# A change to a kernel

A Trainium2 kernel in raw Bass. Each change is traced through the code before it is run; then its result is given, and at the end why.

## The inputs

From the reference program:

~~~python
D_MODEL = 2048
BATCH = 1
SEQ = 256
DEPTH = 1
HEAD_DIM = 128
A_Q_HEADS = 8
A_KV_HEADS = 2
A_WINDOW = 128
A_BLOCK = 128
B_HEADS = 8
GRID_W = 64
B_WIN_R = 8
B_WIN_C = 16
B_QBLK_R = 8
B_QBLK_C = 16
D_FF = 5632
MACARON_W = 0.5
RMS_EPS = 1e-6
NEG_INF = -1e30
A_Q_W = A_Q_HEADS * HEAD_DIM
A_KV_W = A_KV_HEADS * HEAD_DIM
B_W = B_HEADS * HEAD_DIM
IN_PROJ_W = A_Q_W + 2 * A_KV_W + 3 * B_W + 2 * D_MODEL
kernel_name = "hybrid_window_gqa_natten2d_macaron"
_drawn_inputs = setup_inputs
def setup_inputs(seed: int = 0) -> dict:
    key = jax.random.key(seed)
    ks = jax.random.split(key, 20)
    f32 = jnp.float32
    def w(k, shape, fan_in):
        return jax.random.normal(k, shape, f32) * (fan_in ** -0.5)
    def gain(k):
        return 1.0 + 0.05 * jax.random.normal(k, (DEPTH, D_MODEL), f32)
    return {
        "x": jax.random.normal(ks[0], (BATCH, SEQ, D_MODEL), f32),
        "ffn1_pre_g": gain(ks[1]),
        "ffn1_w_in": w(ks[2], (DEPTH, D_MODEL, 2 * D_FF), D_MODEL),
        "ffn1_w_out": w(ks[3], (DEPTH, D_FF, D_MODEL), D_FF),
        "ffn1_post_g": gain(ks[4]),
        "mix_pre_g": gain(ks[5]),
        "w_in": w(ks[6], (DEPTH, D_MODEL, IN_PROJ_W), D_MODEL),
        "b_gate": 0.01 * jax.random.normal(ks[7], (DEPTH, 2 * D_MODEL), f32),
        "sink_a": jax.random.normal(ks[8], (DEPTH, A_Q_HEADS), f32),
        "rpb_b": 0.02 * jax.random.normal(ks[9], (DEPTH, B_HEADS, 2 * B_WIN_R - 1, 2 * B_WIN_C - 1), f32),
        "w_up_a": w(ks[10], (DEPTH, A_Q_W, D_MODEL), A_Q_W),
        "w_up_b": w(ks[11], (DEPTH, B_W, D_MODEL), B_W),
        "w_out": w(ks[12], (DEPTH, D_MODEL, D_MODEL), D_MODEL),
        "mix_post_g": gain(ks[13]),
        "ffn2_pre_g": gain(ks[14]),
        "ffn2_w_in": w(ks[15], (DEPTH, D_MODEL, 2 * D_FF), D_MODEL),
        "ffn2_w_out": w(ks[16], (DEPTH, D_FF, D_MODEL), D_FF),
        "ffn2_post_g": gain(ks[17]),
    }
def setup_inputs(seed=0):
    import zlib
    import numpy as np
    out = dict(_drawn_inputs(seed))
    spreads = {}
    factors = {'b_gate': 8.0, 'rpb_b': 6.602, 'ffn2_post_g': 3.582}
    for name, (base, spread) in spreads.items():
        noise = np.random.default_rng([zlib.crc32(name.encode()), seed]).standard_normal(out[name].shape)
        drawn = base * np.exp(spread * noise) if base else spread * noise
        out[name] = __import__('jax').numpy.asarray(drawn.astype(out[name].dtype))
    for name, factor in factors.items():
        out[name] = (out[name] * factor).astype(out[name].dtype)
    return out
~~~

## The kernel

This version passes the check below. Parts that the changes do not touch are left out, as marked.

~~~python
import concourse.bass as bass
from concourse import mybir
import numpy as np
F32 = mybir.dt.float32
F32R = mybir.dt.float32r
ALU = mybir.AluOpType
ACT = mybir.ActivationFunctionType
AX = mybir.AxisListType
P = 128
SEQ = 256
TT = SEQ // P
D = 2048
DC = D // P
DFF = 5632
FC = DFF // P
NB = 512
QK_BLOCKS = 9
GATE_BLOCKS = 2 * D // NB
A_Q, A_KV, B_H = 8, 2, 8
HD = 128
SCALE = HD ** -0.5
GRID_W, ROWS = 64, SEQ // 64
RPB_C = 31
RPB_USED = 2 * ROWS - 1
PADW = 2 * GRID_W - 1
# ... lines 26 to 32 stand in the diff
FFN_IN_BLOCKS = 2 * DFF // NB
OUT_BLOCKS = D // NB
C_F1IN = 0
C_F1OUT = C_F1IN + FFN_IN_BLOCKS * DC
C_QKV = C_F1OUT + OUT_BLOCKS * FC
C_GATE = C_QKV + QK_BLOCKS * DC
C_UP = C_GATE + GATE_BLOCKS * DC
C_WOUT = C_UP + OUT_BLOCKS * 2 * A_Q
C_F2IN = C_WOUT + OUT_BLOCKS * DC
C_F2OUT = C_F2IN + FFN_IN_BLOCKS * DC
C_END = C_F2OUT + OUT_BLOCKS * FC
B_F1IN = 0
B_F1OUT = B_F1IN + FFN_IN_BLOCKS
B_QKV = B_F1OUT + OUT_BLOCKS
B_GATE = B_QKV + QK_BLOCKS
B_UP = B_GATE + GATE_BLOCKS
B_WOUT = B_UP + 2 * OUT_BLOCKS
B_F2IN = B_WOUT + OUT_BLOCKS
B_F2OUT = B_F2IN + FFN_IN_BLOCKS
B_END = B_F2OUT + OUT_BLOCKS
M_F1 = 0
M_MIX = FFN_IN_BLOCKS // 2
M_F2 = M_MIX + OUT_BLOCKS
QK_HEADS = [(0, 4), (4, 4), (8, 2), (10, 4), (14, 4), (18, 4), (22, 4)]
SLOPES = [2.0 ** (-8.0 * (i + 1) / A_Q) for i in range(A_Q)]
def freed_before(b):
    return b // 2 * TT
def chunks_through(b):
    for first_b, first_c, chunks in ((B_F2OUT, C_F2OUT, FC), (B_F2IN, C_F2IN, DC), (B_WOUT, C_WOUT, DC), (B_UP, C_UP, 8),
# ... lines 62 to 67 stand in the diff
    from contextlib import ExitStack
    ctx = ExitStack()
    with ctx:
        at = [((nc.sbuf_base + 31) // 32) * 32]
        def place(name, shape, dt, offset=None):
            size = int(np.prod(shape[1:])) * 4
            if offset is None:
                size = -(-size // 32) * 32
                offset = at[0]
                at[0] += size
            return nc.alloc_sbuf_tensor_at(name, shape, dt, offset=offset), offset
        h, _ = place("h", [P, TT, D], F32)
        XH, _ = place("XH", [P, DC, SEQ], F32R)
        XL, o_xl = place("XL", [P, DC, SEQ], F32R)
        MH, o_m = place("MH", [P, FC, SEQ], F32R)
        ML, _ = place("ML", [P, FC, SEQ], F32R)
        raw, _ = place("raw", [P, RAW, 2, NB], F32)
        WH, _ = place("WH", [P, WS, NB], F32R)
        WL, _ = place("WL", [P, WS, NB], F32R)
        tmp, o_tmp = place("tmp", [P, TT, NB], F32)
        YL, o_yl = place("YL", [P, 8, 2, SEQ], F32R)
        ident, _ = place("ident", [P, P], F32)
        gainT, _ = place("gainT", [P, 3 * DC], F32)
        sink, _ = place("sink", [P, A_Q], F32)
        ssq, _ = place("ssq", [P, 6, TT, OUT_BLOCKS], F32)
        ms, _ = place("ms", [P, 6, TT], F32)
        rstd, _ = place("rstd", [P, 6, TT], F32)
        neghalf, _ = place("neghalf", [P, TT], F32)
        smax, _ = place("smax", [P, 16, TT], F32)
        nmax, _ = place("nmax", [P, 16, TT], F32)
        psum_, _ = place("psum_", [P, 16, TT], F32)
        esink, _ = place("esink", [P, 16, TT], F32)
        rinv, _ = place("rinv", [P, 16, TT], F32)
        fg, _ = place("fg", [P, TT, D], F32, o_yl)
        gp_ffn, _ = place("gp_ffn", [P, D], F32, o_xl)
        o = o_m
        QT, _ = place("QT", [P, 26, SEQ], F32, o); o += 26 * SEQ * 4
        V, _ = place("V", [P, TT, 10 * HD], F32, o); o += TT * 10 * HD * 4
        o_gates = o
        gates, _ = place("gates", [P, TT, 2 * D], F32, o); o += TT * 2 * D * 4
        biasB, _ = place("biasB", [P, B_H, TT, SEQ], F32, o)
        YH, _ = place("YH", [P, 8, 2, SEQ], F32R, o); o += 8 * 2 * SEQ * 4
        distA, _ = place("distA", [P, TT, SEQ], F32, o); o += TT * SEQ * 4
        o_mask = o
# ... lines 112 to 117 stand in the diff
        rpad, _ = place("rpad", [B_H * RPB_USED, PADW], F32, o_yl)
        xT, _ = place("xT", [P, DC, SEQ], F32, o_yl)
        gainsT, _ = place("gainsT", [P, 3 * DC], F32, o_tmp)
# ... lines 121 to 126 stand in the diff
        x_landed = [sem(f"x_landed{i}") for i in range(OUT_BLOCKS)]
        raw_landed = [sem(f"raw_landed{i}") for i in range(RAW)]
        gain_landed, sink_landed, post_gain_landed, gate_bias_landed, masks_landed = map(
            sem, ["gain_landed", "sink_landed", "post_gain_landed", "gate_bias_landed", "masks_landed"])
        rpb_landed = [sem("rpb_landed0"), sem("rpb_landed1")]
        ident_ready, consts_ready, gain_ready, bias_ready = map(
# ... lines 133 to 138 stand in the diff
        m_ready, mt_turned, mt_hi, mt_lo = map(sem, ["m_ready", "mt_turned", "mt_hi", "mt_lo"])
        qt_turned, qt_act, qt_dve = map(sem, ["qt_turned", "qt_act", "qt_dve"])
        scores_done, logits_ready, nmax_ready, exp_ready, prob_ready = map(
            sem, ["scores_done", "logits_ready", "nmax_ready", "exp_ready", "prob_ready"])
# ... lines 143 to 153 left out
        def _(sp):
# ... lines 155 to 161 left out
            def ffn(c_in, c_out, wi, wo, begun=0):
                if begun:
                    load(c_in + begun, wi[(begun - DC) * P:, :], 2 * DC - begun, DFF)
                    load(c_in + 2 * DC, wi, DC, NB)
                else:
                    load(c_in, wi, DC, 0)
                with sp.Fori(1 if begun else 0, DFF // NB - 1) as i:
                    load(c_in + DC, wi, DC, i * NB + DFF, i * (2 * DC))
                    load(c_in + 2 * DC, wi, DC, i * NB + NB, i * (2 * DC))
                load(c_out - DC, wi, DC, 2 * DFF - NB)
                for b in range(OUT_BLOCKS):
                    load(c_out + b * FC, wo, FC, b * NB)
# ... lines 174 to 189 left out
                load(C_UP + u * 16 + 8, UPB, 8, u * NB)
# ... lines 191 to 199 stand in the diff
        def _(pool):
            pool.memset(ident[:, :], 0.0).then_inc(ident_ready, 1)
            pool.wait_ge(ident_ready, 1)
            pool.affine_select(out=ident[:, :], in_=ident[:, :], compare_op=ALU.not_equal, fill=1.0, base=0,
                               pattern=[[-1, P]], channel_multiplier=1).then_inc(ident_ready, 1)
# ... lines 205 to 212 stand in the diff
            pool.wait_ge(pad_zeroed, 1)
            for hd in range(B_H):
                pool.dma_start(rpad[hd * RPB_USED:(hd + 1) * RPB_USED, GRID_W - 16:GRID_W - 16 + RPB_C],
                               rpb_b[0, hd, 8 - ROWS:7 + ROWS, :]).then_inc(pad_landed, 16)
            pool.wait_ge(pad_landed, 16 * B_H)
            for hd in range(B_H):
                pool.wait_ge(chunk_done, RPB_FIRST + hd * RPB_EVERY)
                rows = slice(hd * RPB_USED, (hd + 1) * RPB_USED)
                pool.dma_start(rscr[:].rearrange("(a c b) -> a c b", c=GRID_W, b=PADW)[rows],
                               rpad[rows, :].unsqueeze(1).broadcast_to([RPB_USED, GRID_W, PADW])).then_inc(pad_stored, 16)
# ... lines 223 to 268 stand in the diff
                if count >= TT:
# ... lines 270 to 276 stand in the diff
                act.activation(tmp[:, t, :], h[:, t, j * NB:(j + 1) * NB], ACT.Square,
# ... lines 278 to 284 stand in the diff
                                   scale=rstd[:, norm, t:t + 1]).then_inc(acc_freed[b % 2], 1)
            def turned_hi(j, dst, first, di=0):
# ... lines 287 to 290 left out
            def out_squares(b, norm, j):
                act.wait_ge(chunk_done, chunks_through(b))
                for t in range(TT):
# ... lines 294 to 313 stand in the diff
                            h_square(0, c // TT + 1, c % TT)
                        if c == 14:
                            silu_gate(b_in, m0, norm)
                    for c in range(DC):
                        split_hi(c_in + 2 * DC + c)
                        if c == 14:
                            turned_hi(m0, MH, 0)
                with act.Fori(1 if n == 0 else 0, DFF // NB - 1) as i:
                    for c in range(DC):
                        split_hi(c_in + DC + c, i * (2 * DC))
                        if c == 8:
                            silu_gate(b_in, m0, norm, i)
                    for c in range(DC):
                        split_hi(c_in + 2 * DC + c, i * (2 * DC))
                        if c == 14:
                            turned_hi(m0, MH, i * 4, i)
                last = DFF // NB - 1
                for c in range(DC):
                    split_hi(c_out - DC + c)
                    if c == 8:
                        silu_gate(b_out - 2, m0 + last, norm)
                for b in range(OUT_BLOCKS):
                    for c in range(FC):
                        split_hi(c_out + b * FC + c)
                        if b == 0 and c == 14:
                            turned_hi(m0 + last, MH, 4 * last)
                        if b and c == 8:
                            out_squares(b_out + b - 1, norm + 1, b - 1)
# ... lines 342 to 367 left out
            def sigmoids(u):
                for side in range(2):
                    b = B_GATE + side * OUT_BLOCKS + u
                    act.wait_ge(acc_freed[b % 2], freed_before(b) + TT)
                    for t in range(TT):
                        g = gates[:, t, side * D + u * NB:side * D + (u + 1) * NB]
                        act.activation(g, g, ACT.Sigmoid).then_inc(sig_ready, 1)
# ... lines 375 to 384 stand in the diff
                    if c == 12 and b - 1 < len(QK_HEADS):
# ... lines 386 to 407 left out
            for b in range(OUT_BLOCKS):
                for c in range(DC):
                    split_hi(C_WOUT + b * DC + c)
                    if b and c == 8:
# ... lines 412 to 421 stand in the diff
            def done(ins):
                steps[0] += 1
                ins.then_inc(dve_step, 1)
# ... lines 425 to 459 stand in the diff
                                             op0=ALU.mult, op1=ALU.mult).then_inc(acc_freed[b % 2], 1)
            def turned_lo(j, hi, lo, first, di=0):
                for t in range(TT):
                    dve.wait_ge(mt_hi, TT * j + t + 1 + TT * di)
                    dve.tensor_tensor(lo[:, bass.ds(first, 4), t * P:(t + 1) * P],
# ... lines 465 to 495 stand in the diff
                            dve.wait_ge(squares_ready, TT * OUT_BLOCKS)
                            mean_square(0)
# ... lines 498 to 515 left out
                for b in range(OUT_BLOCKS):
                    for c in range(FC):
                        split_lo(c_out + b * FC + c)
                        if b == 0 and c == 8:
                            gate_times_up(b_out - 1, norm)
# ... lines 521 to 532 stand in the diff
                    a, r = acc[:, 2 * (b % 2) + t, :], rstd[:, 2, t:t + 1]
                    if q in (0, 1, 3, 4):
                        dve.tensor_scalar(tmp[:, t, :], a, r, SCALE, ALU.mult, ALU.mult).then_inc(acc_freed[b % 2], 1)
                    elif q in (5, 6):
                        dve.tensor_scalar(tmp[:, t, :], a, r, None, ALU.mult).then_inc(acc_freed[b % 2], 1)
                    elif q == 2:
                        half = A_KV * HD
                        dve.tensor_scalar(tmp[:, t, 0:half], a[:, 0:half], r, None, ALU.mult)
                        dve.tensor_scalar(V[:, t, 0:half], a[:, half:2 * half], r, None, ALU.mult).then_inc(acc_freed[b % 2], 1)
                    else:
                        v0 = A_KV * HD + (q - 7) * NB
                        dve.tensor_scalar(V[:, t, v0:v0 + NB], a, r, None, ALU.mult).then_inc(acc_freed[b % 2], 1)
            def mask_bias(hd):
                dve.wait_ge(masks_landed, 32)
                dve.wait_ge(rpb_landed[hd % 2], 16 * ROWS * (hd // 2 + 1))
                dve.tensor_tensor(biasB[:, hd, :, :], biasB[:, hd, :, :], maskB[:, :, :], ALU.add).then_inc(bias_ready, 1)
            def copy_qt(q, first, k):
                dve.wait_ge(qt_turned, q + 1)
                dve.tensor_copy(QT[:, first:first + k, P:2 * P],
                                tp[:, 3, 0:k * P].rearrange("p (a b) -> p a b", a=k)).then_inc(qt_dve, 1)
# ... lines 553 to 599 left out
            def mix_b(u):
# ... lines 601 to 607 left out
                for t in range(TT):
                    g = gates[:, t, D + u * NB:D + (u + 1) * NB]
                    dve.tensor_tensor(tmp[:, t, :], tmp[:, t, :], g, ALU.add).then_inc(m_ready, 1)
# ... lines 611 to 620 stand in the diff
                    if c == 8:
# ... lines 622 to 634 stand in the diff
                        split_y_lo(2 * g - 1, g - 1, 0)
# ... lines 636 to 662 left out
            for b in range(OUT_BLOCKS):
                for c in range(DC):
# ... lines 665 to 668 left out
                        mix_b(OUT_BLOCKS - 1)
# ... lines 670 to 712 stand in the diff
                    for a in range(4):
# ... lines 714 to 720 stand in the diff
                    for c in range(DC):
                        chunk(c_in + DC + c, b, XH[:, c, :], XL[:, c, :], c == 0, c == DC - 1, i * (2 * DC))
                    b = b_in + 2
                    acc_free(b, i)
                    for c in range(DC):
                        if c == 5:
                            pe.wait_ge(acc_freed[(b - 1) % 2], freed_before(b - 1) + TT + 2 * i)
                            turn_m(m0, i)
                        chunk(c_in + 2 * DC + c, b, XH[:, c, :], XL[:, c, :], c == 0, c == DC - 1, i * (2 * DC))
                last = DFF // NB - 1
                b = b_out - 1
# ... lines 732 to 738 stand in the diff
                        if j == 0 and c == 0:
                            pe.wait_ge(mt_lo, 1 + TT * (m0 + last))
                        if j == 0 and c == 5:
                            pe.wait_ge(acc_freed[(b - 1) % 2], freed_before(b - 1) + TT)
                            turn_m(m0 + last)
# ... lines 744 to 749 stand in the diff
# ... lines 750 to 752 left out
                for t in range(TT):
                    for a in range(k):
                        tr = pe.transpose(tp[:, 2 + t, a * P:(a + 1) * P], tmp[:, t, a * P:(a + 1) * P], ident[:, :])
# ... lines 756 to 775 left out
            def weighted_values(n, v0):
# ... lines 777 to 782 left out
                for kt in range(TT):
                    mm = pe.matmul(tp[:, 2, 0:SEQ], V[:, kt, v0:v0 + HD], probT[:, kt, :], start=kt == 0, stop=kt == TT - 1)
                mm.then_inc(y_done, 1)
            pe.wait_ge(ident_ready, 2)
# ... lines 787 to 794 stand in the diff
# ... lines 795 to 812 left out
            for u in range(OUT_BLOCKS):
                for side in range(2):
                    b = B_UP + 2 * u + side
                    acc_free(b)
                    for c in range(8):
# ... lines 818 to 821 left out
                        if u and side == 0 and c == 5:
# ... lines 823 to 829 stand in the diff
# ... lines 830 to 834 left out
# ... lines 835 to 841 stand in the diff
    t = np.arange(SEQ)
# ... lines 843 to 864 left out
~~~

## The check

Each version is built for the chip and then run in the instruction-level simulator with its race detector on. The run must end, and the outputs must be finite and agree with the reference within bounds. A version can fail by a data race, a semaphore race, a deadlock, NaN or inf, wrong values, a read of memory that it has not written, or a refusal by the build. The simulator fills memory that was never written with NaN and refuses most reads of bytes that still belong to an earlier tile.

## Change 1, to the kernel above

~~~diff
--- before.py
+++ after.py
@@ -26,7 +26,8 @@
 EPS = 1e-6
 RAW = 4
 WS = 8
-AHEAD = WS - 1
+SKEW = 8
+UNITS = 24
 RPB_FIRST = 32
 RPB_EVERY = 36
 WARM = 16
@@ -62,6 +63,16 @@
                                      (B_QKV, C_QKV, DC), (B_F1OUT, C_F1OUT, FC), (B_F1IN, C_F1IN, DC)):
         if b >= first_b:
             return first_c + (b - first_b + 1) * chunks
+def in_second_ring(c):
+    return any(n - WS <= c < n or n + WS <= c < n + 2 * WS for n in (C_QKV, C_F2IN))
+def slots_of(c):
+    return 2 * WS if any(n - WS <= c < n + 2 * WS for n in (C_QKV, C_F2IN)) else WS
+def roots_through(norm, t=0):
+    return norm + norm // 2 + 1 + (t if norm % 2 else 0)
+def unit_tile(u):
+    if u < 2 * SKEW:
+        return u % SKEW, range(u // SKEW, u // SKEW + 1)
+    return u - SKEW, range(TT)
 def layer_kernel(nc, x, ffn1_pre_g, ffn1_w_in, ffn1_w_out, ffn1_post_g, mix_pre_g, w_in, b_gate,
                  sink_a, rpb_b, w_up_a, w_up_b, w_out, mix_post_g, ffn2_pre_g, ffn2_w_in,
                  ffn2_w_out, ffn2_post_g, alibi_dist, natten_mask, x_turned, pre_gains, out):
@@ -112,6 +123,8 @@
         maskB, _ = place("maskB", [P, TT, SEQ], F32, o); o += TT * SEQ * 4
         assert o == o_m + 2 * FC * SEQ * 4
         gp_mix, _ = place("gp_mix", [P, D], F32, o_gates)
+        EH, _ = place("EH", [P, WS, NB], F32R, o_m)
+        EL, _ = place("EL", [P, WS, NB], F32R, o_m + FC * SEQ * 4)
         prob = [place("prob_b", [P, TT, SEQ], F32, o_tmp)[0],
                 place("prob_a", [P, TT, SEQ], F32, o_mask)[0]]
         probT, _ = place("probT", [P, TT, SEQ], F32, o_tmp + TT * SEQ * 4)
@@ -121,6 +134,15 @@
         rscr = nc.dram_tensor("rpb_padded", [B_H * RPB_USED * GRID_W * PADW], F32)
         acc = ctx.enter_context(nc.psum_tensor("acc", [P, 4, NB], F32))
         tp = ctx.enter_context(nc.psum_tensor("tp", [P, 4, NB], F32))
+        def weight_hi(c):
+            return (EH if in_second_ring(c) else WH)[:, c % WS, :]
+        def weight_lo(c):
+            return (EL if in_second_ring(c) else WL)[:, c % WS, :]
+        def turned(u):
+            return tp[:, u % 4, 0:len(unit_tile(u)[1]) * P]
+        def unit_of(x, u):
+            c, tiles = unit_tile(u)
+            return x[:, c, tiles[0] * P:(tiles[-1] + 1) * P]
         def sem(name):
             return ctx.enter_context(nc.semaphore(name))
         xT_landed = [sem(f"xT_landed{i}") for i in range(OUT_BLOCKS)]
@@ -133,6 +155,7 @@
             sem, ["ident_ready", "consts_ready", "gain_ready", "bias_ready"])
         pad_zeroed, pad_landed, pad_stored = map(sem, ["pad_zeroed", "pad_landed", "pad_stored"])
         hi_ready, lo_ready, chunk_done = sem("hi_ready"), sem("lo_ready"), sem("chunk_done")
+        half_done = sem("half_done")
         acc_freed = [sem("acc_freed0"), sem("acc_freed1")]
         h_ready, xt_turned, xt_hi, xt_lo = map(sem, ["h_ready", "xt_turned", "xt_hi", "xt_lo"])
         squares_ready, ms_ready, rstd_ready = map(sem, ["squares_ready", "ms_ready", "rstd_ready"])
@@ -191,9 +214,9 @@
             for b in range(OUT_BLOCKS):
                 load(C_WOUT + b * DC, WOUT, DC, b * NB)
             ffn(C_F2IN, C_F2OUT, W2I, W2O)
-            for j in range(OUT_BLOCKS):
-                for t in range(TT):
-                    sp.wait_ge(h_ready, 2 * TT * OUT_BLOCKS + TT * j + t + 1)
+            for t in range(TT):
+                for j in range(OUT_BLOCKS):
+                    sp.wait_ge(h_ready, (2 * TT + t) * OUT_BLOCKS + j + 1)
                     sp.dma_start(out_tiles[:, t, j * NB:(j + 1) * NB], h[:, t, j * NB:(j + 1) * NB]).then_inc(stored, 16)
             sp.wait_ge(stored, 16 * TT * OUT_BLOCKS)
         @block.gpsimd
@@ -205,8 +228,11 @@
             pool.dma_start(sink[:, :], sink_a.broadcast_to([P, A_Q])).then_inc(sink_landed, 16)
             def inverse_root(n):
                 pool.wait_ge(consts_ready, 1)
-                pool.wait_ge(ms_ready, n + 1)
+                pool.wait_ge(ms_ready, roots_through(n))
                 pool.tensor_tensor(rstd[:, n, :], ms[:, n, :], neghalf[:, :], ALU.pow).then_inc(rstd_ready, 1)
+            def inverse_root_of(n, t):
+                pool.wait_ge(ms_ready, roots_through(n, t))
+                pool.tensor_tensor(rstd[:, n, t:t + 1], ms[:, n, t:t + 1], neghalf[:, t:t + 1], ALU.pow).then_inc(rstd_ready, 1)
             inverse_root(0)
             pool.wait_ge(xt_lo, DC)
             pool.memset(rpad[:, :], 0.0).then_inc(pad_zeroed, 1)
@@ -223,46 +249,51 @@
             pool.wait_ge(pad_stored, 16 * B_H)
             pool.wait_ge(chunk_done, C_F1OUT)
             pool.dma_start(gp_ffn[:, :], ffn1_post_g.broadcast_to([P, D])).then_inc(post_gain_landed, 16)
+            for t in range(TT):
+                inverse_root_of(1, t)
             pool.wait_ge(chunk_done, C_QKV)
             pool.dma_start(distA[:, :, :], alibi_dist.rearrange("(t p) k -> p t k", p=P)).then_inc(masks_landed, 16)
             pool.dma_start(maskB[:, :, :], natten_mask.rearrange("(t p) k -> p t k", p=P)).then_inc(masks_landed, 16)
-            inverse_root(1)
             inverse_root(2)
             for hd in range(B_H):
-                pool.wait_ge(chunk_done, C_QKV + hd * DC + 12)
                 for r in range(ROWS):
+                    pool.wait_ge(chunk_done, C_QKV + hd * DC + 12 + 4 * r)
                     half = slice((r % 2) * GRID_W, (r % 2 + 1) * GRID_W)
                     first = (hd * RPB_USED + ROWS - 1 - r) * GRID_W * PADW + GRID_W - 1
                     src = bass.AP(rscr, first, [[PADW - 1, GRID_W], [GRID_W * PADW, ROWS], [1, GRID_W]])
                     dst = biasB[half, hd, r // 2, :].rearrange("p (a b) -> p a b", a=ROWS)
                     pool.dma_start(dst, src).then_inc(rpb_landed[hd % 2], 16)
-                pool.wait_ge(chunk_done, C_QKV + hd * DC + DC + 4)
-                if hd:
-                    pool.wait_ge(gate_bias_landed, 16 * TT * hd)
-                cols = slice(hd * NB, (hd + 1) * NB)
+            for b in range(GATE_BLOCKS):
+                pool.wait_ge(chunk_done, C_GATE + b * DC + 2)
+                if b:
+                    pool.wait_ge(gate_bias_landed, 16 * TT * b)
+                cols = slice(b * NB, (b + 1) * NB)
                 for t in range(TT):
                     pool.dma_start(gates[:, t, cols], b_gate[:, cols].broadcast_to([P, NB])).then_inc(gate_bias_landed, 16)
             pool.wait_ge(m_ready, TT * OUT_BLOCKS)
             pool.dma_start(gp_mix[:, :], mix_post_g.broadcast_to([P, D])).then_inc(post_gain_landed, 16)
-            inverse_root(3)
+            for t in range(TT):
+                inverse_root_of(3, t)
             inverse_root(4)
             pool.wait_ge(chunk_done, C_F2OUT)
             pool.dma_start(gp_ffn[:, :], ffn2_post_g.broadcast_to([P, D])).then_inc(post_gain_landed, 16)
-            inverse_root(5)
+            for t in range(TT):
+                inverse_root_of(5, t)
         @block.scalar
         def _(act):
             def split_hi(c, more=0):
                 if c % 2 == 0:
                     act.wait_ge(raw_landed[c // 2 % RAW], 16 * (c // 2 // RAW + 1) + more * (16 // (2 * RAW)))
                 if c >= WS:
-                    act.wait_ge(chunk_done, c - WS + 1 + more)
-                act.activation(WH[:, c % WS, :], raw[:, c // 2 % RAW, c % 2, :], ACT.Copy).then_inc(hi_ready, 1)
-            def normed_hi(n, c):
-                if n:
-                    act.wait_ge(xt_turned, DC * (n - 1) + c + 1)
-                else:
-                    act.wait_ge(xT_landed[c // 4], 16)
-                act.activation(XH[:, c, :], tp[:, c % 4, 0:SEQ] if n else xT[:, c, :], ACT.Copy,
+                    act.wait_ge(chunk_done, c - slots_of(c) + 1 + more)
+                act.activation(weight_hi(c), raw[:, c // 2 % RAW, c % 2, :], ACT.Copy).then_inc(hi_ready, 1)
+            def first_hi(c):
+                act.wait_ge(xT_landed[c // 4], 16)
+                act.activation(XH[:, c, :], xT[:, c, :], ACT.Copy, scale=gainT[:, c:c + 1]).then_inc(xt_hi, 1)
+            def normed_hi(n, u):
+                c = unit_tile(u)[0]
+                act.wait_ge(xt_turned, UNITS * (n - 1) + u + 1)
+                act.activation(unit_of(XH, u), turned(u), ACT.Copy,
                                scale=gainT[:, n * DC + c:n * DC + c + 1]).then_inc(xt_hi, 1)
             def squares_before(norm, j, t):
                 count = TT * OUT_BLOCKS * norm + TT * j + t
@@ -270,7 +301,7 @@
                     act.wait_ge(squares_ready, count - TT + 1)
             def h_square(n, j, t):
                 if n:
-                    act.wait_ge(h_ready, TT * OUT_BLOCKS * (n - 1) + TT * (j + 1))
+                    act.wait_ge(h_ready, OUT_BLOCKS * (TT * (n - 1) + t) + j + 1)
                 else:
                     act.wait_ge(x_landed[j], 16)
                 squares_before(2 * n, j, t)
@@ -278,7 +309,7 @@
                                accum_out=ssq[:, 2 * n, t, j:j + 1]).then_inc(squares_ready, 1)
             def silu_gate(b, j, norm, di=0):
                 act.wait_ge(chunk_done, chunks_through(b) + 2 * DC * di)
-                act.wait_ge(rstd_ready, norm + 1)
+                act.wait_ge(rstd_ready, roots_through(norm))
                 act.wait_ge(mt_turned, j + 1 + di)
                 for t in range(TT):
                     act.activation(tmp[:, t, :], acc[:, 2 * (b % 2) + t, :], ACT.Silu,
@@ -294,20 +325,47 @@
                     squares_before(norm, j, t)
                     act.activation(tmp[:, t, :], acc[:, 2 * (b % 2) + t, :], ACT.Square,
                                    accum_out=ssq[:, norm, t, j:j + 1]).then_inc(squares_ready, 1)
-            def first_block(n, chunk, ahead):
-                for c in range(DC):
-                    normed_hi(n, c)
-                    if c >= ahead:
-                        split_hi(chunk + c)
-                    k = c - 4 if n else c - 14
-                    if 0 <= k < TT * OUT_BLOCKS:
-                        h_square(n, k // TT, k % TT)
-            def split_ahead(chunk):
-                for c in range(AHEAD):
+            def half_squares(b, norm, t):
+                if t == 0:
+                    act.wait_ge(half_done, norm // 2 + 1)
+                else:
+                    act.wait_ge(chunk_done, chunks_through(b))
+                squares_before(norm, OUT_BLOCKS - 1, t)
+                act.activation(tmp[:, t, :], acc[:, 2 * (b % 2) + t, :], ACT.Square,
+                               accum_out=ssq[:, norm, t, OUT_BLOCKS - 1:OUT_BLOCKS]).then_inc(squares_ready, 1)
+            def enter(n, chunk, b_last):
+                for c in range(WS):
                     split_hi(chunk + c)
-            def ffn(c_in, c_out, b_in, b_out, m0, norm, n, ahead):
-                first_block(n, c_in, ahead)
+                half_squares(b_last, 2 * n - 1, 0)
+                for c in range(8, 11):
+                    split_hi(chunk + c)
+                for u in range(4):
+                    normed_hi(n, u)
+                half_squares(b_last, 2 * n - 1, 1)
+                for u in range(4, 8):
+                    normed_hi(n, u)
+                split_hi(chunk + 11)
+                for u in range(8, 12):
+                    normed_hi(n, u)
+                split_hi(chunk + 12)
+                for u in range(12, 16):
+                    normed_hi(n, u)
+                for c in range(13, 15):
+                    split_hi(chunk + c)
+                for u in range(16, 20):
+                    normed_hi(n, u)
+                split_hi(chunk + 15)
+                for j in range(OUT_BLOCKS):
+                    for t in range(TT):
+                        h_square(n, j, t)
+                    normed_hi(n, 20 + j)
+            def ffn(c_in, c_out, b_in, b_out, m0, norm, n):
                 if n == 0:
+                    for c in range(DC):
+                        first_hi(c)
+                        split_hi(c_in + c)
+                        if c >= 14:
+                            h_square(0, 0, c - 14)
                     for c in range(DC):
                         split_hi(c_in + DC + c)
                         if c < 6:
@@ -375,10 +433,8 @@
             act.wait_ge(ident_ready, 2)
             act.activation(neghalf[:, :], ident[:, 0:TT], ACT.Copy, scale=0.0, bias=-0.5).then_inc(consts_ready, 1)
             act.wait_ge(mt_lo, 1)
-            ffn(C_F1IN, C_F1OUT, B_F1IN, B_F1OUT, M_F1, 0, 0, 0)
-            split_ahead(C_QKV)
-            out_squares(B_QKV - 1, 1, 3)
-            first_block(1, C_QKV, AHEAD)
+            ffn(C_F1IN, C_F1OUT, B_F1IN, B_F1OUT, M_F1, 0, 0)
+            enter(1, C_QKV, B_QKV - 1)
             for b in range(1, QK_BLOCKS):
                 for c in range(DC):
                     split_hi(C_QKV + b * DC + c)
@@ -412,10 +468,10 @@
                         out_squares(B_WOUT + b - 1, 3, b - 1)
                     if b == 0 and c == 14:
                         turned_hi(M_MIX + 3, XH, 12)
-            split_ahead(C_F2IN)
-            out_squares(B_F2IN - 1, 3, 3)
-            ffn(C_F2IN, C_F2OUT, B_F2IN, B_F2OUT, M_F2, 4, 2, AHEAD)
-            out_squares(B_END - 1, 5, 3)
+            enter(2, C_F2IN, B_F2IN - 1)
+            ffn(C_F2IN, C_F2OUT, B_F2IN, B_F2OUT, M_F2, 4, 2)
+            for t in range(TT):
+                half_squares(B_END - 1, 5, t)
         @block.vector
         def _(dve):
             steps = [0]
@@ -425,35 +481,29 @@
                 dve.wait_ge(dve_step, steps[0])
             def split_lo(c, more=0):
                 dve.wait_ge(hi_ready, c + 1 + more)
-                dve.tensor_tensor(WL[:, c % WS, :], raw[:, c // 2 % RAW, c % 2, :],
-                                  WH[:, c % WS, :].bitcast(F32), ALU.subtract).then_inc(lo_ready, 1)
-            def normed_lo(n, c):
-                dve.wait_ge(xt_hi, DC * n + c + 1)
-                dve.scalar_tensor_tensor(out=XL[:, c, :], in0=tp[:, c % 4, 0:SEQ] if n else xT[:, c, :],
-                                         scalar=gainT[:, n * DC + c:n * DC + c + 1], in1=XH[:, c, :].bitcast(F32),
+                dve.tensor_tensor(weight_lo(c), raw[:, c // 2 % RAW, c % 2, :],
+                                  weight_hi(c).bitcast(F32), ALU.subtract).then_inc(lo_ready, 1)
+            def first_lo(c):
+                dve.wait_ge(xt_hi, c + 1)
+                dve.scalar_tensor_tensor(out=XL[:, c, :], in0=xT[:, c, :], scalar=gainT[:, c:c + 1],
+                                         in1=XH[:, c, :].bitcast(F32), op0=ALU.mult, op1=ALU.subtract).then_inc(xt_lo, 1)
+            def normed_lo(n, u):
+                c = unit_tile(u)[0]
+                dve.wait_ge(xt_hi, DC + UNITS * (n - 1) + u + 1)
+                dve.scalar_tensor_tensor(out=unit_of(XL, u), in0=turned(u),
+                                         scalar=gainT[:, n * DC + c:n * DC + c + 1], in1=unit_of(XH, u).bitcast(F32),
                                          op0=ALU.mult, op1=ALU.subtract).then_inc(xt_lo, 1)
             def mean_square(norm):
                 done(dve.reduce_sum(ms[:, norm, :], ssq[:, norm, :, :], AX.X))
                 dve.tensor_scalar(ms[:, norm, :], ms[:, norm, :], 1.0 / D, EPS, ALU.mult, ALU.add).then_inc(ms_ready, 1)
-            def first_block(n, chunk, ahead):
-                for c in range(DC):
-                    if n and c == 0:
-                        update_h(n - 1, 0)
-                    if n and c % 4 == 0 and c < DC - 4:
-                        update_h(n - 1, c // 4 + 1)
-                    normed_lo(n, c)
-                    if c >= ahead:
-                        split_lo(chunk + c)
-                if n:
-                    dve.wait_ge(squares_ready, TT * OUT_BLOCKS * (2 * n + 1))
-                    mean_square(2 * n)
-            def split_ahead(chunk):
-                for c in range(AHEAD):
-                    split_lo(chunk + c)
+            def mean_square_of(norm, t):
+                dve.wait_ge(squares_ready, TT * OUT_BLOCKS * norm + TT * (OUT_BLOCKS - 1) + t + 1)
+                done(dve.reduce_sum(ms[:, norm, t:t + 1], ssq[:, norm, t, :], AX.X))
+                dve.tensor_scalar(ms[:, norm, t:t + 1], ms[:, norm, t:t + 1], 1.0 / D, EPS, ALU.mult, ALU.add).then_inc(ms_ready, 1)
             def gate_times_up(b, norm, di=0):
                 dve.wait_ge(chunk_done, chunks_through(b) + 2 * DC * di)
                 dve.wait_ge(acc_freed[(b - 1) % 2], freed_before(b - 1) + TT + 2 * di)
-                dve.wait_ge(rstd_ready, norm + 1)
+                dve.wait_ge(rstd_ready, roots_through(norm))
                 for t in range(TT):
                     dve.scalar_tensor_tensor(out=tmp[:, t, :], in0=acc[:, 2 * (b % 2) + t, :],
                                              scalar=rstd[:, norm, t:t + 1], in1=tmp[:, t, :],
@@ -465,31 +515,73 @@
                                       tp[:, t, :].rearrange("p (a b) -> p a b", a=4),
                                       hi[:, bass.ds(first, 4), t * P:(t + 1) * P].bitcast(F32),
                                       ALU.subtract).then_inc(mt_lo, 1)
-            def times_post_gain(b, n, j, gp, weight, tiles=range(TT)):
+            def times_post_gain(b, n, j, gp, weight, t):
+                dve.wait_ge(post_gain_landed, 16 * (n + 1))
+                dve.wait_ge(squares_ready, TT * OUT_BLOCKS * (2 * n + 1) + TT * j + t + 1)
+                dve.scalar_tensor_tensor(out=fg[:, t, j * NB:(j + 1) * NB], in0=acc[:, 2 * (b % 2) + t, :],
+                                         scalar=weight, in1=gp[:, j * NB:(j + 1) * NB],
+                                         op0=ALU.mult, op1=ALU.mult).then_inc(acc_freed[b % 2], 1)
+            def block_times_post_gain(b, n, j, gp, weight):
                 dve.wait_ge(chunk_done, chunks_through(b))
-                dve.wait_ge(post_gain_landed, 16 * (n + 1))
-                for t in tiles:
-                    dve.wait_ge(squares_ready, TT * OUT_BLOCKS * (2 * n + 1) + TT * j + t + 1)
-                    dve.scalar_tensor_tensor(out=fg[:, t, j * NB:(j + 1) * NB], in0=acc[:, 2 * (b % 2) + t, :],
-                                             scalar=weight, in1=gp[:, j * NB:(j + 1) * NB],
-                                             op0=ALU.mult, op1=ALU.mult).then_inc(acc_freed[b % 2], 1)
-            def post_norm(n, b_last, gp, weight):
-                times_post_gain(b_last, n, OUT_BLOCKS - 1, gp, weight, (0,))
-                dve.wait_ge(squares_ready, TT * OUT_BLOCKS * (2 * n + 2))
-                mean_square(2 * n + 1)
-                times_post_gain(b_last, n, OUT_BLOCKS - 1, gp, weight, (1,))
-                for b in (b_last - 1, b_last):
-                    dve.wait_ge(acc_freed[b % 2], freed_before(b) + TT)
-                dve.wait_ge(rstd_ready, 2 * n + 2)
-            def update_h(n, j):
+                for t in range(TT):
+                    times_post_gain(b, n, j, gp, weight, t)
+            def half_times_post_gain(b, n, gp, weight, t):
+                if t == 0:
+                    dve.wait_ge(half_done, n + 1)
+                else:
+                    dve.wait_ge(chunk_done, chunks_through(b))
+                times_post_gain(b, n, OUT_BLOCKS - 1, gp, weight, t)
+            def scaled(b_last, n, t):
+                dve.wait_ge(acc_freed[(b_last - 1) % 2], freed_before(b_last - 1) + TT)
+                dve.wait_ge(acc_freed[b_last % 2], freed_before(b_last) + t + 1)
+                dve.wait_ge(rstd_ready, roots_through(2 * n + 1, t))
+            def update_h(n, t, j):
                 cols = slice(j * NB, (j + 1) * NB)
-                for t in range(TT):
-                    dve.scalar_tensor_tensor(out=h[:, t, cols], in0=fg[:, t, cols],
-                                             scalar=rstd[:, 2 * n + 1, t:t + 1], in1=h[:, t, cols],
-                                             op0=ALU.mult, op1=ALU.add).then_inc(h_ready, 1)
-            def ffn(c_in, c_out, b_in, b_out, m0, norm, n, ahead):
-                first_block(n, c_in, ahead)
+                dve.scalar_tensor_tensor(out=h[:, t, cols], in0=fg[:, t, cols],
+                                         scalar=rstd[:, 2 * n + 1, t:t + 1], in1=h[:, t, cols],
+                                         op0=ALU.mult, op1=ALU.add).then_inc(h_ready, 1)
+            def enter(n, chunk, b_last, gp, weight):
+                for c in range(WS):
+                    split_lo(chunk + c)
+                mean_square_of(2 * n - 1, 0)
+                half_times_post_gain(b_last, n - 1, gp, weight, 0)
+                split_lo(chunk + 8)
+                scaled(b_last, n - 1, 0)
+                for j in range(OUT_BLOCKS):
+                    update_h(n - 1, 0, j)
+                for u in range(4):
+                    normed_lo(n, u)
+                mean_square_of(2 * n - 1, 1)
+                half_times_post_gain(b_last, n - 1, gp, weight, 1)
+                for u in range(4, 6):
+                    normed_lo(n, u)
+                scaled(b_last, n - 1, 1)
+                for j in range(OUT_BLOCKS):
+                    update_h(n - 1, 1, j)
+                    for u in range(2 * j + 6, 2 * j + 8):
+                        if j < 3:
+                            normed_lo(n, u)
+                split_lo(chunk + 9)
+                for u in range(12, 14):
+                    normed_lo(n, u)
+                split_lo(chunk + 10)
+                for u in range(14, 16):
+                    normed_lo(n, u)
+                for c in range(11, 14):
+                    split_lo(chunk + c)
+                for u in range(16, 20):
+                    normed_lo(n, u)
+                for c in range(14, DC):
+                    split_lo(chunk + c)
+                for u in range(20, UNITS):
+                    normed_lo(n, u)
+                dve.wait_ge(squares_ready, TT * OUT_BLOCKS * (2 * n + 1))
+                mean_square(2 * n)
+            def ffn(c_in, c_out, b_in, b_out, m0, norm, n):
                 if n == 0:
+                    for c in range(DC):
+                        first_lo(c)
+                        split_lo(c_in + c)
                     for c in range(DC):
                         split_lo(c_in + DC + c)
                         if c == 8:
@@ -521,12 +613,12 @@
                         if b == 0 and c == 14:
                             turned_lo(m0 + last, MH, ML, 4 * last)
                         if b and c == 8:
-                            times_post_gain(b_out + b - 1, n, b - 1, gp_ffn, 0.5)
+                            block_times_post_gain(b_out + b - 1, n, b - 1, gp_ffn, 0.5)
             def read_qkv(q):
                 b = B_QKV + q
                 dve.wait_ge(chunk_done, chunks_through(b))
                 if q == 0:
-                    dve.wait_ge(rstd_ready, 3)
+                    dve.wait_ge(rstd_ready, roots_through(2))
                 else:
                     dve.wait_ge(qt_turned, min(q, len(QK_HEADS)))
                 for t in range(TT):
@@ -611,10 +703,8 @@
             dve.wait_ge(gain_landed, 16)
             dve.tensor_copy(gainT[:, :], gainsT[:, :]).then_inc(mt_lo, 1)
             dve.wait_ge(mt_lo, 1)
-            ffn(C_F1IN, C_F1OUT, B_F1IN, B_F1OUT, M_F1, 0, 0, 0)
-            split_ahead(C_QKV)
-            post_norm(0, B_QKV - 1, gp_ffn, 0.5)
-            first_block(1, C_QKV, AHEAD)
+            ffn(C_F1IN, C_F1OUT, B_F1IN, B_F1OUT, M_F1, 0, 0)
+            enter(1, C_QKV, B_QKV - 1, gp_ffn, 0.5)
             for b in range(1, QK_BLOCKS):
                 for c in range(DC):
                     split_lo(C_QKV + b * DC + c)
@@ -622,13 +712,15 @@
                         read_qkv(b - 1)
                     if c == 12 and b - 1 < len(QK_HEADS):
                         copy_qt(b - 1, *QK_HEADS[b - 1])
-                    if c == 14:
-                        mask_bias(b - 1)
+                    if b >= 2 and c == 14:
+                        mask_bias(b - 2)
             dve.wait_ge(sink_landed, 16)
             dve.wait_ge(masks_landed, 32)
             for g in range(GATE_BLOCKS):
                 for c in range(DC):
                     split_lo(C_GATE + g * DC + c)
+                    if c == 4 and g == 0:
+                        mask_bias(B_H - 1)
                     if c == 2 and g:
                         split_y_lo(2 * g - 2, g - 1, 1)
                     if c == 5 and g:
@@ -670,43 +762,73 @@
                     if b == 0 and c == 14:
                         turned_lo(M_MIX + 3, XH, XL, 12)
                     if b and c == 8:
-                        times_post_gain(B_WOUT + b - 1, 1, b - 1, gp_mix, 1.0)
-            split_ahead(C_F2IN)
-            post_norm(1, B_F2IN - 1, gp_mix, 1.0)
-            ffn(C_F2IN, C_F2OUT, B_F2IN, B_F2OUT, M_F2, 4, 2, AHEAD)
-            post_norm(2, B_END - 1, gp_ffn, 0.5)
-            for j in range(OUT_BLOCKS):
-                update_h(2, j)
+                        block_times_post_gain(B_WOUT + b - 1, 1, b - 1, gp_mix, 1.0)
+            enter(2, C_F2IN, B_F2IN - 1, gp_mix, 1.0)
+            ffn(C_F2IN, C_F2OUT, B_F2IN, B_F2OUT, M_F2, 4, 2)
+            for t in range(TT):
+                mean_square_of(5, t)
+                half_times_post_gain(B_END - 1, 2, gp_ffn, 0.5, t)
+                scaled(B_END - 1, 2, t)
+                for j in range(OUT_BLOCKS):
+                    update_h(2, t, j)
         @block.tensor
         def _(pe):
+            def half(c, b, t, hi, lo, first, last):
+                a, tok = acc[:, 2 * (b % 2) + t, :], slice(t * P, (t + 1) * P)
+                pe.matmul(a, hi[:, tok], weight_hi(c), start=first, stop=False)
+                pe.matmul(a, hi[:, tok], weight_lo(c), start=False, stop=False)
+                return pe.matmul(a, lo[:, tok], weight_hi(c), start=False, stop=last)
             def chunk(c, b, hi, lo, first, last, more=0):
                 pe.wait_ge(lo_ready, c + 1 + more)
-                w = c % WS
-                for t in range(TT):
-                    a, tok = acc[:, 2 * (b % 2) + t, :], slice(t * P, (t + 1) * P)
-                    pe.matmul(a, hi[:, tok], WH[:, w, :], start=first, stop=False)
-                    pe.matmul(a, hi[:, tok], WL[:, w, :], start=False, stop=False)
-                    mm = pe.matmul(a, lo[:, tok], WH[:, w, :], start=False, stop=last)
+                for t in range(TT):
+                    mm = half(c, b, t, hi, lo, first, last)
                 mm.then_inc(chunk_done, 1)
+            def skewed_block(c0, b, chunks, hi, lo, n):
+                acc_free(b)
+                for c in range(chunks - SKEW):
+                    chunk(c0 + c, b, hi[:, c, :], lo[:, c, :], c == 0, False)
+                for c in range(chunks - SKEW, chunks):
+                    pe.wait_ge(lo_ready, c0 + c + 1)
+                    mm = half(c0 + c, b, 0, hi[:, c, :], lo[:, c, :], c == 0, c == chunks - 1)
+                mm.then_inc(half_done, 1)
+                for c in range(chunks - SKEW, chunks):
+                    if n and c == chunks - 1:
+                        for u in range(4):
+                            turn_h(n, u)
+                    half(c0 + c, b, 1, hi[:, c, :], lo[:, c, :], c == 0, c == chunks - 1).then_inc(chunk_done, 1)
             def acc_free(b, di=0):
                 if freed_before(b):
                     pe.wait_ge(acc_freed[b % 2], freed_before(b) + 2 * di)
-            def turn_h(n, c):
-                pe.wait_ge(h_ready, TT * OUT_BLOCKS * (n - 1) + TT * (c // 4 + 1))
-                if c >= 4:
-                    pe.wait_ge(xt_lo, DC * n + c - 3)
-                for t in range(TT):
-                    tr = pe.transpose(tp[:, c % 4, t * P:(t + 1) * P], h[:, t, c * P:(c + 1) * P], ident[:, :])
+            def turn_h(n, u):
+                c, tiles = unit_tile(u)
+                pe.wait_ge(h_ready, OUT_BLOCKS * (TT * (n - 1) + tiles[-1]) + c // 4 + 1)
+                if u >= 4:
+                    pe.wait_ge(xt_lo, DC + UNITS * (n - 1) + u - 3)
+                for k, t in enumerate(tiles):
+                    tr = pe.transpose(tp[:, u % 4, k * P:(k + 1) * P], h[:, t, c * P:(c + 1) * P], ident[:, :])
                 tr.then_inc(xt_turned, 1)
-            def first_block(n, c0, b):
-                for c in range(4 if n else 0):
-                    turn_h(n, c)
+            def first_block(c0, b):
                 acc_free(b)
                 for c in range(DC):
-                    pe.wait_ge(xt_lo, DC * n + c + 1)
+                    pe.wait_ge(xt_lo, c + 1)
                     chunk(c0 + c, b, XH[:, c, :], XL[:, c, :], c == 0, c == DC - 1)
-                    if n and c + 4 < DC:
-                        turn_h(n, c + 4)
+            def enter(n, c0, b):
+                units = DC + UNITS * (n - 1)
+                acc_free(b)
+                for c in range(SKEW):
+                    pe.wait_ge(xt_lo, units + c + 1)
+                    pe.wait_ge(lo_ready, c0 + c + 1)
+                    half(c0 + c, b, 0, XH[:, c, :], XL[:, c, :], c == 0, False)
+                    turn_h(n, c + 4)
+                for c in range(SKEW):
+                    pe.wait_ge(xt_lo, units + SKEW + c + 1)
+                    half(c0 + c, b, 1, XH[:, c, :], XL[:, c, :], c == 0, False).then_inc(chunk_done, 1)
+                    turn_h(n, SKEW + c + 4)
+                for c in range(SKEW, DC):
+                    pe.wait_ge(xt_lo, units + SKEW + c + 1)
+                    chunk(c0 + c, b, XH[:, c, :], XL[:, c, :], False, c == DC - 1)
+                    if SKEW + c + 4 < UNITS:
+                        turn_h(n, SKEW + c + 4)
             def turn_m(j, di=0):
                 pe.wait_ge(mt_lo, 1 + TT * j + TT * di)
                 for t in range(TT):
@@ -714,7 +836,6 @@
                         tr = pe.transpose(tp[:, t, a * P:(a + 1) * P], tmp[:, t, a * P:(a + 1) * P], ident[:, :])
                 tr.then_inc(mt_turned, 1)
             def ffn(c_in, c_out, b_in, b_out, m0, n):
-                first_block(n, c_in, b_in)
                 acc_free(b_in + 1)
                 with pe.Fori(0, DFF // NB - 1) as i:
                     b = b_in + 1
@@ -732,7 +853,7 @@
                 acc_free(b)
                 for c in range(DC):
                     chunk(c_out - DC + c, b, XH[:, c, :], XL[:, c, :], c == 0, c == DC - 1)
-                for j in range(OUT_BLOCKS):
+                for j in range(OUT_BLOCKS - 1):
                     b = b_out + j
                     acc_free(b)
                     for c in range(FC):
@@ -744,6 +865,7 @@
                         if j == 0 and c == 4 * last:
                             pe.wait_ge(mt_lo, 1 + TT * (m0 + last + 1))
                         chunk(c_out + j * FC + c, b, MH[:, c, :], ML[:, c, :], c == 0, c == FC - 1)
+                skewed_block(c_out + (OUT_BLOCKS - 1) * FC, b_out + OUT_BLOCKS - 1, FC, MH, ML, n)
             def turn_qk(q, k):
                 b = B_QKV + q
                 pe.wait_ge(acc_freed[b % 2], freed_before(b) + TT)
@@ -787,8 +909,9 @@
             for k in range(WARM):
                 tr = pe.transpose(tp[:, 3, 0:P], ident[:, :], ident[:, :])
             tr.then_inc(mt_turned, 1)
-            ffn(C_F1IN, C_F1OUT, B_F1IN, B_F1OUT, M_F1, 0)
-            first_block(1, C_QKV, B_QKV)
+            first_block(C_F1IN, B_F1IN)
+            ffn(C_F1IN, C_F1OUT, B_F1IN, B_F1OUT, M_F1, 1)
+            enter(1, C_QKV, B_QKV)
             for j in range(1, QK_BLOCKS):
                 acc_free(B_QKV + j)
                 for c in range(DC):
@@ -823,7 +946,7 @@
                             pe.wait_ge(m_ready, TT * u)
                             turn_m(M_MIX + u - 1)
                         chunk(C_UP + u * 16 + side * 8 + c, b, YH[:, c, side, :], YL[:, c, side, :], c == 0, c == 7)
-            for j in range(OUT_BLOCKS):
+            for j in range(OUT_BLOCKS - 1):
                 b = B_WOUT + j
                 acc_free(b)
                 for c in range(DC):
@@ -835,7 +958,9 @@
                     if j == 0 and c == 12:
                         pe.wait_ge(mt_lo, 1 + TT * (M_MIX + 4))
                     chunk(C_WOUT + j * DC + c, b, XH[:, c, :], XL[:, c, :], c == 0, c == DC - 1)
-            ffn(C_F2IN, C_F2OUT, B_F2IN, B_F2OUT, M_F2, 2)
+            skewed_block(C_WOUT + (OUT_BLOCKS - 1) * DC, B_WOUT + OUT_BLOCKS - 1, DC, XH, XL, 2)
+            enter(2, C_F2IN, B_F2IN)
+            ffn(C_F2IN, C_F2OUT, B_F2IN, B_F2OUT, M_F2, 0)
 INPUTS = ["x", "ffn1_pre_g", "ffn1_w_in", "ffn1_w_out", "ffn1_post_g", "mix_pre_g", "w_in", "b_gate", "sink_a",
           "rpb_b", "w_up_a", "w_up_b", "w_out", "mix_post_g", "ffn2_pre_g", "ffn2_w_in", "ffn2_w_out", "ffn2_post_g"]
 def window_constants():
~~~

### Trace

1. Hunks in order.
 - Constants: `SKEW`, `UNITS`, and helpers for ring, roots and units.
 - `EH`/`EL` lie over `o_m`. The new semaphore is `half_done`.
 - The SP store order is now t-major.
 - Pool: per-tile roots, the `rpb_landed` DMAs gated per row, gate-bias loads moved after all heads.
 - ACT and DVE: `enter`, `half_squares`, per-tile `h_ready`. `mask_bias` moves from `b - 1` to `b - 2`, with head 7 in gate block 0.
 - PE: `half`, `skewed_block`, `enter`.

2. Does the second ring overwrite live bytes? `EH` takes 8*512*4 = 16384 bytes at `o_m`, which is MH chunks 0..15; `EL` takes ML chunks 0..15. With n = `C_QKV`, chunk n-8 has 16 slots, so ACT waits for `chunk_done` n-23. That means chunk 20 of the last 44-chunk block is done, so MH and ML 0..15 have been read. Chunk n+8 waits n-7, so chunk n-8 is done. Chunks n..n+7 reuse WH after chunks n-16..n-9. Chunk n+16 waits n+9, past WH's last user. Closed.

3. What else lies there? QT is 26624 bytes and V 10240, so `o_gates` is at 36864. `gp_mix` ends at 45056, exactly where `EL` begins (44*1024). `EL` crosses gates, but gate-bias loads now wait for `C_GATE + b*DC + 2`, after the QKV ring is finished. In the second use the gates have gone through `m_ready` before the last WOUT block. `biasB` begins at 69632, beyond `EL`'s end at 61440.

4. `gp_ffn` covers XL chunks 0..7. `normed_lo` for units 0..3 writes XL chunks 0..3 before `half_times_post_gain(..., 1)`. That call reads gp columns 1536..2047, bytes 6144..8191, which are chunks 6 and 7. They are written only by later units on the same DVE, all behind the `acc_freed` wait in `scaled(..., 1)`, which covers that read. No overlap there.

5. In WOUT's skewed block, half 1 still reads `hi[:, tok]` for t=1 while units 0..3 write tile 0. The columns are disjoint. PSUM: for b_last = 25 the halves are banks 2 and 3, and DVE waits `squares_ready` per tile before following ACT on a bank. QKV block 26 uses banks 0 and 1 after `acc_free`. The tp banks turn over through `xt_lo`, u-3.

6. Does `enter` deadlock? PE half 0 gives `half_done`. ACT splits n..n+7, squares tile 0, and its splits 8..10 need `chunk_done` up to n-5, which the first seven half-1 chunks supply. DVE then scales and updates tile 0; PE's `turn_h` 0..3 needs only that, and the last half-1 chunk follows. Unit 16 is turned at half-1 c=4; DVE needs `split_lo` 11..13 first, and ACT has issued 13 and 14 before unit 16. Unit 20..23 turns fall in the c=8..11 trips, as `SKEW + c + 4 < UNITS` demands. The chain proceeds.

7. Do root counts agree? `roots_through`: 1; 2,3; 4; 5,6; 7; 8,9. Pool issues in that order and DVE raises `ms_ready` in that order. `h_ready` totals 8 per norm, t-major, which matches the waits in `turn_h`, `h_square` and SP.

8. The moved `mask_bias`. DVE waits `rpb_landed[hd % 2]` for `16 * ROWS * (hd // 2 + 1)`. Heads hd and hd+2 share one semaphore, so hd+2's DMAs must not be able to increment it before that wait for hd passes, unless they are ordered after the increments that the wait counts. Before the change, `mask_bias(hd)` ran in block hd+1 at c=14, and hd+2's DMAs waited for `C_QKV + (hd+2)*16 + 12`. Reaching that needed splits that DVE issues after the `mask_bias(hd)` wait, so the two were ordered.

9. Now take hd=0. Its wait for 64 stands in block 2 after `split_lo` of chunk 32+14 = 46. Head 2, r=0, is issued at `C_QKV + 2*DC + 12 + 0` = 44, so it needs only chunks 0..43 done. PE needs `lo_ready` through chunk 43 for that, and DVE has supplied it before reaching `mask_bias(0)`. Head 2's r=0 DMA may therefore raise `rpb_landed[0]` by 16 while DVE has not passed its wait for 64. For r=1 the threshold is 48, which needs splits after the wait, so r=0 alone escapes.

10. Does another line order head 0's landing before head 2's issue? The Pool loop waits only on `chunk_done`; `gate_bias_landed` waits have moved behind the whole head loop and concern another semaphore. The only printed wait on `rpb_landed` is DVE's. The Trainium skill, on DMA, states that two DMAs on one queue are not ordered in completion, and that two in flight sharing one semaphore let a later one's increments fill the count. So three rows of head 0 plus one row of head 2 can make 64, and `biasB[:, 0]` would be read with a row not landed.

11. Is this repeated? Head 1 with head 3: wait after split 62, issue at 60. The last such pair is heads 5 and 7: wait in block 7 after chunk 126, issue at 124. Heads 6 and 7 have no successor. In time, head 0's last row is issued at chunk 24, some 20 chunks earlier, so the values would normally be right; the fault is one of ordering.

12. Remaining: the moved `mask_bias(7)` in gate block 0 at c=4 needs `chunk_done` 136 of 144, already supplied by splits behind it. The readers of `bias_ready` and the waits on `gate_bias_landed` at DVE are left out.

13. Weighing: the ring, overlays, counts and PE order close. The one fault is that `rpb_landed[hd % 2]` can be raised by head hd+2's r=0 before the wait for head hd. The expected report is a wait that different increments can meet, before any data comparison. The reservation is that the usual timing lands the old rows long before and DVE usually runs ahead of PE, so a detector that looks only at actual times might not report it.

Verdict before the run: it fails with a semaphore race (chance of passing: 30 in 100).

### Result

The version failed with a semaphore race.

~~~text
SemaphoreRace: Pool (I-1309) increments semaphore 117:rpb_landed0 from 64 to 80 and is not ordered after DVE (I-5288)'s wait for it >= 64, which can be met by Pool (I-1293) (incremented it to 16), Pool (I-1295) (incremented it to 32), Pool (I-1297) (incremented it to 48), Pool (I-1299) (incremented it to 64) and also by Pool (I-1295) (incremented it to 32), Pool (I-1297) (incremented it to 48), Pool (I-1299) (incremented it to 64) and this update: on hardware the wait may pass after either.
~~~

## Trying a fix

Step 9 found it: I-5288 is the wait for 64 in `mask_bias(0)`, I-1293 to I-1299 are head 0's rows, and I-1309 (64 to 80) is head 2's r=0. The wait must precede `split_lo` of chunk 43; moving it keeps the row-wise issue.

~~~diff
--- before.py
+++ after.py
@@ -713,5 +713,5 @@
                     if c == 12 and b - 1 < len(QK_HEADS):
                         copy_qt(b - 1, *QK_HEADS[b - 1])
-                    if b >= 2 and c == 14:
+                    if b >= 2 and c == 10:
                         mask_bias(b - 2)
             dve.wait_ge(sink_landed, 16)
~~~

Head hd+2's r=0 needs chunk 11 of block hd+2 done, hence `split_lo` of that chunk, which now follows the wait for head hd. One trip later would be too late. The wait needs only `C_QKV + hd * DC + 24` chunks, split long before, so no cycle appears. Head 7 has no successor. The remaining risk is a second fault hidden in the new entry blocks or in left-out lines. Chance of passing: 85 in 100.

The patched version passed the check.

The pass confirms the order in the simulator; the patched version was not run on a chip. The patch cures the fault for the six heads that have a successor on their semaphore, 0 to 5, since later splits gate each successor's first row. It gives up four chunks of distance between a head's last row and its wait. The forecast's "needs only" falls short: the row DMAs also stand behind `inverse_root(2)` and `pad_stored`, both earlier, so no cycle follows.

## Why change 1 failed

The deciding rule, in the message and on the Trainium skill's DMA page: increments that the wait does not count must not be able to take the place of those it counts. Such an increment is safe if ordered after the wait, or after the increments that the wait counts; head 2's first row had neither order. Before the change the wait followed split 16 + 14 = 30, well ahead of issue 44.

The page reports stale data from shared counts on trn2, so a chip could add the mask to an unlanded row.

The trace in hindsight. The forecast before the run was right. Step 9 decided it, with step 10 naming the mixed count that the message also lists. Step 13's doubt, that a detector going by actual times might stay silent, is settled: the checker reports the missing order itself. The pass of the patched version agrees with the closings of steps 2 to 7 on the ring, overlays, root counts and PE order, in the simulator only. Step 12 left the readers of `bias_ready` and the waits on `gate_bias_landed` open, since those lines are left out. No second fault showed.

To carry over. When a wait on a semaphore shared in turn by several DMA groups is moved later, or the next group's issue is gated earlier, recompute whether that group's first DMA can be issued before the wait for the earlier group has passed, without being ordered after the increments which that wait counts.
